# A change to a kernel

A Trainium2 kernel in Tile. Each change is traced through the code before it is run; then its result is given, and at the end why.

## The inputs

From the reference program:

~~~python
D_MODEL = 1024
BATCH = 1
SEQ = 256
DEPTH = 2
CHUNK = 64
Q_BLOCK = 128
EPS = 1e-6
GLA_HEADS = 4
GLA_DK = 64
GLA_DV = 128
GLA_RANK = 16
GLA_TAU = 16.0
DSA_HEADS = 4
DSA_HD = 128
IDX_HEADS = 8
IDX_HD = 64
TOPK_MAX = 256
DIFF_HEADS = 4
DIFF_HD = 64
BR_W = 512
N_BRANCH = 3
SIZES = [
    GLA_HEADS * GLA_DK, GLA_HEADS * GLA_DK, GLA_HEADS * GLA_DV, GLA_RANK, BR_W,
    DSA_HEADS * DSA_HD, DSA_HEADS * DSA_HD, DSA_HEADS * DSA_HD,
    IDX_HEADS * IDX_HD, IDX_HD, IDX_HEADS, BR_W,
    DIFF_HEADS * 2 * DIFF_HD, DIFF_HEADS * 2 * DIFF_HD, DIFF_HEADS * 2 * DIFF_HD, BR_W,
    N_BRANCH * D_MODEL,
]
N_IN = int(sum(SIZES))
SPLIT_AT = [int(s) for s in np.cumsum(SIZES)[:-1]]
kernel_name = "hybrid_gla_dsa_diff_chunk_causal"
F32 = jnp.float32
_drawn_inputs = setup_inputs
def setup_inputs(seed: int = 0) -> dict:
    key = jax.random.key(seed)
    ks = jax.random.split(key, 16)
    nrm = jax.random.normal
    L = DEPTH
    return {
        "x": nrm(ks[0], (BATCH, SEQ, D_MODEL), F32),
        "norm_g": 1.0 + 0.02 * nrm(ks[1], (L, D_MODEL), F32),
        "w_in": nrm(ks[2], (L, D_MODEL, N_IN), F32) * D_MODEL ** -0.5,
        "gla_wa2": nrm(ks[3], (L, GLA_RANK, GLA_HEADS * GLA_DK), F32) * GLA_RANK ** -0.5,
        "gla_ba": 1.0 + 0.1 * nrm(ks[4], (L, GLA_HEADS * GLA_DK), F32),
        "gla_norm_g": 1.0 + 0.02 * nrm(ks[5], (L, GLA_DV), F32),
        "dsa_qn_g": 1.0 + 0.02 * nrm(ks[6], (L, DSA_HD), F32),
        "dsa_kn_g": 1.0 + 0.02 * nrm(ks[7], (L, DSA_HD), F32),
        "diff_qn_g": 1.0 + 0.02 * nrm(ks[8], (L, DIFF_HD), F32),
        "diff_kn_g": 1.0 + 0.02 * nrm(ks[9], (L, DIFF_HD), F32),
        "diff_lq1": 0.1 * nrm(ks[10], (L, DIFF_HD), F32),
        "diff_lk1": 0.1 * nrm(ks[11], (L, DIFF_HD), F32),
        "diff_lq2": 0.1 * nrm(ks[12], (L, DIFF_HD), F32),
        "diff_lk2": 0.1 * nrm(ks[13], (L, DIFF_HD), F32),
        "w_br": nrm(ks[14], (L, N_BRANCH, BR_W, D_MODEL), F32) * BR_W ** -0.5,
        "w_out": nrm(ks[15], (L, D_MODEL, D_MODEL), F32) * D_MODEL ** -0.5,
    }
def setup_inputs(seed=0):
    import zlib
    import numpy as np
    out = dict(_drawn_inputs(seed))
    spreads = {}
    factors = {'gla_norm_g': 5.429,
     'dsa_qn_g': 8.0,
     'dsa_kn_g': 8.0,
     'diff_qn_g': 6.161,
     'diff_kn_g': 6.248,
     'diff_lq1': 3.288,
     'diff_lk1': 4.727,
     'diff_lq2': 8.0,
     'diff_lk2': 8.0}
    for name, (base, spread) in spreads.items():
        noise = np.random.default_rng([zlib.crc32(name.encode()), seed]).standard_normal(out[name].shape)
        drawn = base * np.exp(spread * noise) if base else spread * noise
        out[name] = __import__('jax').numpy.asarray(drawn.astype(out[name].dtype))
    for name, factor in factors.items():
        out[name] = (out[name] * factor).astype(out[name].dtype)
    return out
~~~

## The kernel

This version passes the check below. Parts that the changes do not touch are left out, as marked.

~~~python
import math
from contextlib import ExitStack
import concourse.bass as bass
import concourse.tile as tile
from concourse import mybir
from concourse._compat import with_exitstack
F32 = mybir.dt.float32
F32R = mybir.dt.float32r
BF16 = mybir.dt.bfloat16
AF = mybir.ActivationFunctionType
OP = mybir.AluOpType
AX = mybir.AxisListType.X
PSUM = bass.MemoryType.PSUM
L, T, D, BR = 2, 256, 1024, 512
P = 128
NOSYNC = mybir.DependencyInfo(mybir.DependencyClass.NoSync, mybir.DependencyReason.DATA)
CH = 512
KD8 = D // P
EPS = 1e-6
SMALL = 104
TOPK = 64
HALVES = ((slice(0, 64), slice(64, 128)), (slice(64, 128), slice(0, 64)))
NEG = -1e30
MASKED = -3.0e38
TAKEN = -3.4028234e38
COL = dict(gq=0, gk=256, gv=512, ga=1024, gz=1040, bq=1552, bk=2064, bv=2576, iq=3088, ik=3600,
           iw=3664, bz=3672, cq=4184, ck=4696, cv=5208, cz=5720, gate=6232)
PAIRS = {"A": ("gate2", "gate3"), "B": ("gate5", "gate1")}
ORDER = ["bq", "cq", "ck", "gate4", "cz", "bk", "cv", "gq", "iq", "B1", "gv", "B5", "bv", "B2", "B6", "gz", "B4",
         "A1", "A5", "B3", "bz", "gate0", "B7", "A2", "A6", "p20", "p00", "A4", "p21", "A3", "A7", "p10", "p01",
         "p11", "out00", "out10", "out01", "out11"]
NAMES = [n for c in ORDER if c[0] not in PAIRS for n in (c,)] + [n for c in PAIRS.values() for n in c]
def units_of(c):
    return 2 if c[0] == "p" or c.startswith("out") else 4
UNIT, NUNIT = {}, 0
# ... lines 36 to 38 left out
PLAN, USE = [], {}
BLOCKS = {"1": (0, 0), "2": (0, 2), "3": (1, 2)}
SUMS = {"5": "t1", "6": "t2", "4": "t4", "7": "t3"}
def plan():
    for c in ORDER:
        if c[0] not in PAIRS:
            entries = [("unit", UNIT[c] + i) for i in range(units_of(c))]
        elif c[1] in BLOCKS:
            n, a = BLOCKS[c[1]]
            entries = [("unit", UNIT[PAIRS[c[0]][n]] + a + i) for i in range(2)]
        else:
            entries = [(SUMS[c[1]], c[0], i) for i in range(2)]
        USE[c] = list(range(len(PLAN), len(PLAN) + len(entries)))
        PLAN.extend(entries)
plan()
NPLAN = len(PLAN)
SUMS_AHEAD, SUMS_ADD = {"t1": 12, "t3": 12}, 4
POOL_LO = []
def columns(*widths):
    at, res = 0, {}
    for name, w in widths:
        res[name] = (at, at + w)
        at += w
    return res, at
PK, NPK = columns(("ind", 2), ("qg", L), ("kg", L), ("dqg", L), ("dkg", L), ("glag", L * P))
PT, NPT = columns(("m0", P), ("m1", P), ("lam", L * 4 * 64))
HOLD = 3
MERGE_WAIT = 0
WARM = 12
AHEAD1 = (0, 2)
Y = dict(sm0=0, qk0=1, qk=3, dsa0=6, dec0=7, diff0=0, gla0=0, att0=6, top=1,
         blog=12, bpT=11, by=14, clog=4, cpT=2, cy=2, za=17, q2=5, st=30, go=9, sums=0)
BUFS = dict(w2=8, kp=28, w4=8, ev=2, raw=4, wt=5, ahead=21)
@with_exitstack
def trunk(ctx: ExitStack, tc: tile.TileContext, x0, x1, units, wsmall, pack, ptmp, wa2b, out):
    nc = tc.nc
    V, A, G = nc.vector, nc.scalar, nc.gpsimd
    class Tensor:
        chained, last = False, None
        def put(self, i):
            if not self.chained:
                self.last = i
            elif self.last is not None:
                tc.add_manual_dep(i.ins, self.last.ins.name, NOSYNC, reason="order")
            return i
        def matmul(self, *a, **k):
            return self.put(nc.tensor.matmul(*a, **k))
        def transpose(self, *a, **k):
            return self.put(nc.tensor.transpose(*a, **k))
    TE = Tensor()
    cp = ctx.enter_context(tc.tile_pool(name="cp", bufs=1))
    wp = ctx.enter_context(tc.tile_pool(name="wp", bufs=1))
    sp = ctx.enter_context(tc.tile_pool(name="sp", bufs=1))
    pp = ctx.enter_context(tc.tile_pool(name="pp", bufs=4, space=PSUM))
    cnt = [0]
    def nm(s):
        cnt[0] += 1
        return f"{s}_{cnt[0]}"
    def w2(shape, dt=F32, n="w2"):
        return sp.tile(shape, dt, tag="w2", bufs=BUFS["w2"], name=nm(n))
    def ev(shape, dt=F32, n="ev"):
        return sp.tile(shape, dt, tag="ev", bufs=BUFS["ev"], name=nm(n))
    def kp(shape, dt=F32, n="kp"):
        return sp.tile(shape, dt, tag="kp", bufs=BUFS["kp"], name=nm(n))
    def w4(shape, dt=F32, n="w4"):
        return sp.tile(shape, dt, tag="w4", bufs=BUFS["w4"], name=nm(n))
    def tiny(w, n="t"):
        return sp.tile([P, w], F32, tag="tiny", bufs=24, name=nm(n))
    def pj(shape, n="pj"):
        return pp.tile(shape, F32, tag="pj", bufs=4, name=nm(n))
    def at(shape, n="at"):
        return pp.tile(shape, F32, tag="at", bufs=4, name=nm(n))
    half = cp.tile([P, 16], F32, name="half")
    warm = cp.tile([P, 16], F32, name="warm")
    hTh = cp.tile([P, KD8, T], F32R, name="hTh")
    hTl = cp.tile([P, KD8, T], F32R, name="hTl")
    xe = cp.tile([P, D + P + L * KD8], F32, name="xe")
    xs = (xe[:, :D], cp.tile([P, D], F32, name="x"))
    HV = [slice(h * 512, h * 512 + 512) for h in range(2)]
    ident, gT = xe[:, D:D + P], xe[:, D + P:]
    pk = cp.tile([P, NPK], F32, name="pk")
    wah = cp.tile([P, L, 256], F32R, name="wah")
    wal = cp.tile([P, L, 256], F32R, name="wal")
    def pkc(name, a=0, b=None):
        s, e = PK[name]
        return pk[:, s + a:(e if b is None else s + b)]
    def ptc(pt, name, a=0, b=None):
        s, e = PT[name]
        return pt[:, s + a:(e if b is None else s + b)]
    class Stream:
        def __init__(self):
            self.raws, self.made, self.splits, self.after, self.sums = [], [], {}, {}, {}
        def hold(self, j, evac):
            if j in self.splits:
                for a, b in zip(self.splits[j], evac):
                    if b is not None:
                        tc.add_manual_dep(a.ins, b.ins.name, NOSYNC, reason="order")
            else:
                self.after[j] = evac
        def load(self):
            j = len(self.raws)
            l, (what, *arg) = j // NPLAN, PLAN[j % NPLAN]
            if what != "unit":
                self.raws.append(self.sums[l, "t3" if what == "t3" else "t1", *arg])
                return
            raw = wp.tile([P, 1024], F32, tag="raw", bufs=BUFS["raw"], name=nm("raw"))
            self.loaded = nc.sync.dma_start(raw, units[l * NUNIT + arg[0]])
            self.raws.append(raw)
        def add(self, l, what, pair, i):
            one, two = PAIRS[pair]
            u = l * NUNIT + (UNIT[two] + 2 if what in ("t2", "t3") else UNIT[one] + (2 if what == "t4" else 0))
            G.dma_start(self.sums[l, "t3" if what == "t3" else "t1", pair, i], units[u + i], accum_op=OP.add)
        def begin_sums(self, j):
            for what, ahead in SUMS_AHEAD.items():
                for n, adds in ((j + ahead, False), (j + ahead - SUMS_ADD, True)):
                    if n >= L * NPLAN or PLAN[n % NPLAN][0] != what:
                        continue
                    l, (_, pair, i) = n // NPLAN, PLAN[n % NPLAN]
                    if adds:
                        self.add(l, what, pair, i)
                    else:
                        t = self.sums[l, what, pair, i] = w4([P, 1024], F32, "sum")
                        order(nc.sync.dma_start(t, units[l * NUNIT + UNIT[PAIRS[pair][1]] + i]), self.loaded)
        def tiles(self):
            hi = wp.tile([P, 1024], F32R, tag="whi", bufs=BUFS["wt"], name=nm("whi"))
            lo = wp.tile([P, 1024], F32R, tag="wlo", bufs=BUFS["wt"], name=nm("wlo"))
            self.made.append((hi.rearrange("p (k n) -> p k n", k=2), lo.rearrange("p (k n) -> p k n", k=2)))
            return hi, lo
        def split(self):
            j = len(self.made)
            self.begin_sums(j)
            raw, (hi, lo) = self.raws[j], self.tiles()
            what, *arg = PLAN[j % NPLAN]
            a = A.activation(hi, raw, AF.Copy)
            if j % NPLAN in POOL_LO:
                self.splits[j] = (a,)
                for h in HV:
                    G.tensor_sub(lo[:, h], raw[:, h], hi[:, h].bitcast(F32))
            else:
                self.splits[j] = (a, V.tensor_sub(lo, raw, hi.bitcast(F32)))
            if what in ("t1", "t2"):
                self.add(j // NPLAN, "t2" if what == "t1" else "t4", *arg)
            if j in self.after:
                self.hold(j, self.after[j])
        def need(self, i, ahead=None):
            ahead = BUFS["ahead"] if ahead is None else ahead
            while len(self.made) < min(L * NPLAN, i + 1 + ahead):
                if len(self.raws) == len(self.made):
                    self.load()
                self.split()
            return self.made[i]
    ws = Stream()
    class Flow:
        def __init__(self):
            self.tasks, self.done = [], set()
        def start(self, gen, wait, need=()):
            self.tasks.append([wait, set(need), gen])
        def pump(self):
            for task in list(self.tasks):
                if not task[1] <= self.done:
                    continue
                if task[0] > 0:
                    task[0] -= 1
                    continue
                TE.chained = True
                try:
                    task[0] = next(task[2]) - 1
# ... lines 206 to 208 left out
        def until(self, marks):
            while not marks <= self.done:
                self.pump()
    flow = Flow()
    def mm3(ps, lh, ll, rh, rl, first, last):
        TE.matmul(ps, lh, rh, start=first, stop=False)
        TE.matmul(ps, lh, rl, start=False, stop=False)
        TE.matmul(ps, ll, rh, start=False, stop=last)
    def rstd(ss, n, dim):
        v, r = tiny(n, "v"), tiny(n, "r")
        G.tensor_scalar(v, ss, 1.0 / dim, EPS, op0=OP.mult, op1=OP.add)
        G.tensor_tensor(r, v, half[:, :n], op=OP.pow)
        return r
    def split(ps, shape, n, mk=None):
        mk = mk or w2
        hi, lo = mk(shape, F32R, n + "h"), mk(shape, F32R, n + "l")
        A.activation(hi, ps, AF.Copy)
        V.tensor_sub(lo, ps, hi.bitcast(F32))
        return hi, lo
    ss = [cp.tile([P, 2], F32, name=f"ss{t}") for t in range(2)]
    def order(a, b):
        tc.add_manual_dep(a.ins, b.ins.name, NOSYNC, reason="order")
    def sumsq_v(t, hf):
        junk = w2([P, 512], F32, "junk")
        xh = xs[t][:, HV[hf]]
        return V.tensor_tensor_reduce(junk, xh, xh, scale=1.0 / D, scalar=0.0, op0=OP.mult, op1=OP.add,
                               accum_out=ss[t][:, hf:hf + 1])
    def sumsq(t, hf):
        junk = w2([P, 512], BF16, "junk")
        return A.activation(junk, xs[t][:, HV[hf]], AF.Square, scale=1.0 / math.sqrt(D), accum_out=ss[t][:, hf:hf + 1])
    def norm_scale(t):
        v, r = tiny(1, "v"), tiny(1, "r")
        a = V.scalar_tensor_tensor(v, ss[t][:, 0:1], EPS, ss[t][:, 1:2], op0=OP.add, op1=OP.add)
        return r, a, G.tensor_tensor(r, v, half[:, :1], op=OP.pow)
    def norm_half(t, hf, r, on_act=False):
        ps = [at([P, 2, P], "hps") for _ in range(2)]
        h = w2([P, 512], F32, "h")
        x = xs[t][:, HV[hf]]
        a = A.activation(h, x, AF.Copy, scale=r) if on_act else V.tensor_scalar_mul(h, x, r)
        for j in range(4):
            TE.transpose(ps[j % 2][:, j // 2], h[:, j * P:(j + 1) * P], ident)
        return ps, a
    def evac(l, t, k, ps):
        tt = slice(t * P, t * P + P)
        g = gT[:, l * KD8 + k:l * KD8 + k + 1]
        src = ps[k // 4][k % 2][:, k % 4 // 2]
        return (A.activation(hTh[:, k, tt], src, AF.Copy, scale=g),
                V.scalar_tensor_tensor(hTl[:, k, tt], src, g, hTh[:, k, tt].bitcast(F32),
                                       op0=OP.mult, op1=OP.subtract))
    def norm_in(l, t):
        r, v, _ = norm_scale(t)
        if t == 0:
            ws.hold(l * NPLAN + 1, (None, v))
        ps = [norm_half(t, hf, r, t in (0,))[0] for hf in range(2)]
        for k in range(KD8):
            e = evac(l, t, k, ps)
        if t == 0:
            ws.hold(l * NPLAN + HOLD, e)
        return e
    def project(jobs):
        for ps, lhs, u, r, nk, ts in jobs:
            for i in r:
                wh, wl = ws.need(u[i])
                for kk in range(2):
                    k = 2 * i + kk
                    for t in ts:
                        mm3(ps[t], *lhs(k, t), wh[:, kk], wl[:, kk], k == 0, k == nk - 1)
                    flow.pump()
    def hT(k, t):
        return hTh[:, k, t * P:(t + 1) * P], hTl[:, k, t * P:(t + 1) * P]
    def accs(c):
        return [pj([P, CH], c) for _ in range(2)]
    def use(l, key):
        return [l * NPLAN + i for i in USE[key]]
    def proj(c, u, lhs=hT):
        ps = accs(c)
        project([(ps, lhs, u, range(len(u)), 2 * len(u), (0, 1))])
        return ps
    def proj_first(l):
        p0, p1 = accs(ORDER[0]), accs(ORDER[1])
        u0, u1 = use(l, ORDER[0]), use(l, ORDER[1])
        n = AHEAD1[l > 0]
        project([(p0, hT, u0, range(4), KD8, (0,)), (p1, hT, u1, range(n), KD8, (0,)),
                 (p0, hT, u0, range(4), KD8, (1,))])
        yield p0
        project([(p1, hT, u1, range(n), KD8, (1,)), (p1, hT, u1, range(n, 4), KD8, (0, 1))])
        yield p1
    def squares(ps, nh, dh):
        ss = tiny(nh, "ss")
        if nh == 4:
            junk = ev([P, CH], BF16, "sq")
            for h in range(nh):
                hs = slice(h * dh, h * dh + dh)
                A.activation(junk[:, hs], ps[:, hs], AF.Square, accum_out=ss[:, h:h + 1])
        else:
            sq = ev([P, CH], F32, "sq")
            A.activation(sq, ps, AF.Square)
            V.tensor_reduce(ss, sq.rearrange("p (h d) -> p h d", h=nh), axis=AX, op=OP.add)
        return rstd(ss, nh, dh)
    def plain(ps):
        n = ev([P, CH], F32, "qn")
        A.activation(n, ps, AF.Copy)
        return n
    def headnorm(ps, nh, dh):
        r = squares(ps, nh, dh)
        n = ev([P, CH], F32, "qn")
        if nh == 4:
            for h in range(nh):
                hs = slice(h * dh, h * dh + dh)
                A.activation(n[:, hs], ps[:, hs], AF.Copy, scale=r[:, h:h + 1])
        else:
            V.tensor_tensor(n.rearrange("p (h d) -> p h d", h=nh), ps.rearrange("p (h d) -> p h d", h=nh),
                            r.unsqueeze(2).to_broadcast([P, nh, dh]), op=OP.mult)
        return n
    def transposed(n):
        ps = at([P, 4, P], "qkT")
        for b in range(4):
            TE.transpose(ps[:, b], n[:, b * P:(b + 1) * P], ident)
        return ps
    def qkT(n, gain, hi, lo):
        ps = transposed(n)
        A.activation(hi, ps, AF.Copy, scale=gain)
        V.scalar_tensor_tensor(lo, ps, gain, hi.bitcast(F32), op0=OP.mult, op1=OP.subtract)
    def silu2(ps, n):
        th = ev([P, CH], F32, "th")
        A.activation(th, ps, AF.Tanh, scale=0.5)
        o = kp([P, CH], F32, n)
        V.scalar_tensor_tensor(o, th, 1.0, ps, op0=OP.add, op1=OP.mult)
        return o
    def yT(y):
        ps = at([P, 4, P], "yT")
        for b in range(4):
            TE.transpose(ps[:, b], y[:, b * P:(b + 1) * P], ident)
        return [[a[:, k] for k in range(4)] for a in split(ps, [P, 4, P], "yT", kp)]
    m01 = cp.tile([P, 2, P], F32R, name="m01")
    gains = cp.tile([P, 2 * L], F32, name="gains")
    nlam = cp.tile([P, L], F32, name="nlam")
    def constants():
        nc.sync.dma_start(pk, pack)
        pt = w4([P, NPT], F32, "pt")
        nc.sync.dma_start(pt, ptmp)
        wa = w2([P, L, 256], F32, "wa")
        nc.sync.dma_start(wa, wa2b)
        A.activation(wah, wa, AF.Copy)
# ... lines 353 to 357 left out
        for l in range(L):
            li = 0.8 - 0.6 * math.exp(-0.3 * l)
            e = tiny(2, "lame")
            for i in range(2):
                pr = sp.tile([P, 64], F32, tag="lamp", bufs=2, name=nm("lamp"))
                s = tiny(1, "lams")
                V.tensor_mul(pr, ptc(pt, "lam", (l * 4 + 2 * i) * 64, (l * 4 + 2 * i + 1) * 64),
                             ptc(pt, "lam", (l * 4 + 2 * i + 1) * 64, (l * 4 + 2 * i + 2) * 64))
                V.tensor_reduce(s, pr, axis=AX, op=OP.add)
                A.activation(e[:, i:i + 1], s, AF.Exp)
            d = tiny(1, "lamd")
            V.tensor_sub(d, e[:, 1:2], e[:, 0:1])
            V.tensor_scalar_add(nlam[:, l:l + 1], d, -li)
    idle = w2([P, CH], BF16, "idle")
    V.memset(idle, 0.0)
    ps = pj([P, CH], "idle")
    for _ in range(WARM):
        TE.matmul(ps, idle[:, :P], idle, start=True, stop=True)
    G.memset(half, -0.5)
    A.activation(warm, half, AF.Tanh)
# ... lines 378 to 383 left out
    def chain(e, ins):
        if e in last:
            order(ins, last[e])
        last[e] = ins
    wt = [ws.tiles() for _ in range(4)]
    def hi(j, h, e):
        c, dst, src = slice(512 * h, 512 * h + 512), wt[j][0], ws.raws[j]
        chain(e, A.activation(dst[:, c], src[:, c], AF.Copy) if e == "A" else G.tensor_copy(dst[:, c], src[:, c]))
    def lo(j, h, e):
        c, (a, b) = slice(512 * h, 512 * h + 512), wt[j]
        chain(e, (V if e == "V" else G).tensor_sub(b[:, c], ws.raws[j][:, c], a[:, c].bitcast(F32)))
    def scale(t):
        r, a, b = norm_scale(t)
        chain("V", a)
        chain("G", b)
        return r
    def scaled(t, r):
        res = []
        for hf in range(2):
            ps, a = norm_half(t, hf, r, hf == 1)
            chain("VA"[hf], a)
            res.append(ps)
        return res
    def evacs(t, ps, *ks):
        for k in ks:
            a, b = evac(0, t, k, ps)
            chain("A", a)
            chain("V", b)
    chain("A", sumsq(0, 0))
    chain("V", sumsq_v(0, 1))
    hi(0, 0, "A")
    hps = scaled(0, scale(0))
    hi(0, 1, "A")
    lo(0, 0, "V")
# ... lines 418 to 433 left out
    hi(3, 0, "A")
    r = scale(1)
    lo(3, 0, "V")
    hi(3, 1, "A")
    hps = scaled(1, r)
    lo(3, 1, "V")
    evacs(1, hps, *range(KD8))
    ws.hold(4, (last["A"], last["V"]))
    merged = []
    for l in range(L):
        li = 0.8 - 0.6 * math.exp(-0.3 * l)
        yTs = {}
        small = []
        bqT = [(kp([P, 4, P], F32R, "bqh"), kp([P, 4, P], F32R, "bql")) for _ in range(2)]
        bkT = (w4([P, 4, T], F32R, "bkh"), w4([P, 4, T], F32R, "bkl"))
        tts = [slice(t * P, t * P + P) for t in range(2)]
        rq = {}
        def row_scale(mark, nh, ps):
            r = rq[mark] = sp.tile([P, nh], F32, tag="rq", bufs=8, name=nm("rq"))
            G.tensor_copy(r, squares(ps, nh, CH // nh))
            return plain(ps)
        def cq_task(mark, ps, dst):
            n = row_scale(mark, 8, ps)
            yield Y["qk"]
            ps, gain = transposed(n), gains[:, L + l:L + l + 1]
            for c, (own, other) in enumerate(HALVES):
                A.activation(dst[c][own], ps[own], AF.Copy, scale=gain[own])
            for c, (own, other) in enumerate(HALVES):
                V.scalar_tensor_tensor(dst[c][other], ps[own], gain[own], dst[c][own].bitcast(F32),
                                       op0=OP.mult, op1=OP.subtract)
            flow.done.add(mark)
        def ck_task(mark, ps, tt):
            n = headnorm(ps, 8, 64)
            yield Y["qk"]
            ps, gain = transposed(n), pkc("dkg", l, l + 1)
            for c, (own, other) in enumerate(HALVES):
                A.activation(ckT[c][own, :, tt], ps[own], AF.Copy, scale=gain[own])
                V.scalar_tensor_tensor(ckT[2 + c][own, :, tt], ps[own], gain[own], ckT[c][own, :, tt].bitcast(F32),
                                       op0=OP.mult, op1=OP.subtract)
                A.activation(ckT[c][other, :, tt], ps[own], AF.Copy, scale=gain[own])
            flow.done.add(mark)
        def qk_task(mark, ps, nh, dh, gain, hi, lo):
            n = row_scale(mark, nh, ps) if mark[:2] == "bq" else headnorm(ps, nh, dh)
            yield Y["qk"]
            qkT(n, gain, hi, lo)
            flow.done.add(mark)
        smT = (sp.tile([P, T], F32R, tag="smh", bufs=1, name=nm("smh")),
               sp.tile([P, T], F32R, tag="sml", bufs=1, name=nm("sml")))
        ikT = (sp.tile([P, T], F32R, tag="ikh", bufs=1, name=nm("ikh")),
               sp.tile([P, T], F32R, tag="ikl", bufs=1, name=nm("ikl")))
        iws = sp.tile([P, 2, 8], F32, tag="iws", bufs=4, name=nm("iws"))
        def load_small():
            wsr = w4([P, KD8 * SMALL], F32, "wsr")
            nc.sync.dma_start(wsr, wsmall[l])
            for h in range(2):
                r = wsr[:, h * 4 * SMALL:(h + 1) * 4 * SMALL]
                hi, lo = (kp([P, 4 * SMALL], F32R, n) for n in ("wsh", "wsl"))
                A.activation(hi, r, AF.Copy)
                V.tensor_sub(lo, r, hi.bitcast(F32))
                small.extend([a[:, k * SMALL:(k + 1) * SMALL] for a in (hi, lo)] for k in range(4))
        def small_task():
# ... lines 495 to 497 left out
            for k in range(KD8):
                mm3(ps, *small[k], hTh[:, k], hTl[:, k], k == 0, k == KD8 - 1)
            sm = w2([P, T], F32, "sm")
            A.activation(sm[:SMALL], ps, AF.Copy)
            A.activation(ikT[0][0:64], ps[0:64], AF.Copy)
# ... lines 503 to 513 left out
        def project_T(c):
            for bp in range(2):
                ps = pj([P, 2, T], c)
                for j in range(2):
                    cb = slice((2 * bp + j) * P, (2 * bp + j + 1) * P)
                    for k in range(KD8):
                        wh, wl = ws.need(use(l, c)[k // 2])
                        mm3(ps[:, j], wh[:, k % 2, cb], wl[:, k % 2, cb], hTh[:, k], hTl[:, k], k == 0, k == KD8 - 1)
                        if k % 4 == 3:
                            flow.pump()
                yield ps
        def split_iq(ps):
            even, odd = w2([P, 2, T], F32R, "iqe"), w2([P, 2, T], F32R, "iqo")
            A.activation(even[0:64], ps[0:64], AF.Copy)
            A.activation(odd[64:P], ps[64:P], AF.Copy)
            V.tensor_sub(even[64:P], ps[0:64], even[0:64].bitcast(F32))
            V.tensor_sub(odd[0:64], ps[64:P], odd[64:P].bitcast(F32))
            return even, odd
        def dsa_index(t):
            S = (t + 1) * P
            acc = sp.tile([P, T], F32, tag="acc", bufs=2, name=nm("acc"))
            first = True
            per = CH // S
            for half_ in range(2):
                for b0 in range(0, 4, per):
                    ps = at([P, per, S], "dots")
                    for j in range(per):
                        b = b0 + j
                        q = iqT[b // 2][half_]
                        TE.matmul(ps[:, j], q[:, b % 2, tts[t]], ikT[0][:, :S], start=True, stop=False)
                        TE.matmul(ps[:, j], q[:, b % 2, tts[t]], ikT[1][:, :S], start=False, stop=True)
                    rl = w2([P, per, S], F32, "relu")
                    A.activation(rl, ps, AF.Relu)
                    for j in range(per):
                        h = 2 * (b0 + j) + half_
                        w = iws[:, t, h:h + 1]
                        if first:
                            V.tensor_scalar(acc[:, :S], rl[:, j], w, 0.0, op0=OP.mult, op1=OP.add)
                        else:
                            V.scalar_tensor_tensor(acc[:, :S], rl[:, j], w, acc[:, :S], op0=OP.mult, op1=OP.add)
                        first = False
                    yield 1
            G.memset(acc[0:64, S - 64:S], MASKED)
            work = sp.tile([P, T], F32, tag="work", bufs=2, name=nm("work"))
            src = acc
            for r in range(TOPK // 8):
                m8 = tiny(8, "m8")
                V.max(m8, src[:, :S])
                V.match_replace(work[:, :S], m8, src[:, :S], TAKEN)
                src = work
                yield Y["top"]
            ns = sp.tile([P, T], BF16, tag="ns", bufs=2, name=nm("ns"))
            nf = sp.tile([P, T], BF16, tag="nf", bufs=1, name=nm("nf"))
            V.tensor_tensor(ns[:, :S], work[:, :S], acc[:, :S], op=OP.is_equal)
            V.tensor_scalar(nf[:, :S], acc[:, :S], 0.0, 0.0, op0=OP.mult, op1=OP.not_equal)
            V.tensor_max(ns[:, :S], ns[:, :S], nf[:, :S])
            G.memset(ns[0:64, S - 64:S], 1.0)
            notsel[t] = ns
        def softmax_rows(ps, j, S, p, negm, sums, i, r):
            A.activation(p, ps[:, j], AF.Exp, bias=negm[:, i:i + 1], scale=r[:, i:i + 1], accum_out=sums[:, i:i + 1])
        def scaled_max(negm, r, ps, i):
            m = tiny(ps.shape[1], "max")
            V.tensor_reduce(m, ps, axis=AX, op=OP.max, negate=True)
            G.tensor_tensor(negm[:, i], m, r[:, i], op=OP.mult)
        def av(pT, vs, t):
            o = at([P, 4, P], "av")
            for h in range(4):
                hs = slice(h * P, h * P + P)
                for s in range(t + 1):
                    mm3(o[:, h], *pT[h][s], vs[s][0][:, hs], vs[s][1][:, hs], s == 0, s == t)
            return o
        def transposed_probs(pt, h0, per, t, pT):
            ps = at([P, per, t + 1, P], "pT")
            for j in range(per):
                for s in range(t + 1):
                    TE.transpose(ps[:, j, s], pt[:, j, s * P:(s + 1) * P], ident)
            hi, lo = split(ps, [P, per, t + 1, P], "pT")
            for j in range(per):
                pT[h0 + j] = [(hi[:, j, s], lo[:, j, s]) for s in range(t + 1)]
        def dsa_attend(t):
            S = (t + 1) * P
            per = CH // S
            sums, negm = tiny(4, "sums"), tiny(4, "negm")
            pT, prob = {}, {}
            for h0 in range(0, 4, per):
                ps = at([P, per, S], "blog")
                for j in range(per):
                    mm3(ps[:, j], bqT[t][0][:, h0 + j], bqT[t][1][:, h0 + j], bkT[0][:, h0 + j, :S],
                        bkT[1][:, h0 + j, :S], True, True)
                V.scalar_tensor_tensor(ps, notsel[t][:, :S].unsqueeze(1).to_broadcast([P, per, S]), NEG, ps,
                                       op0=OP.mult, op1=OP.add)
                scaled_max(negm, rq[f"bq{t}"], ps, slice(h0, h0 + per))
                prob[h0] = w2([P, per, S], F32, "bp")
                for j in range(per):
                    softmax_rows(ps, j, S, prob[h0][:, j], negm, sums, h0 + j, rq[f"bq{t}"])
                yield 1
            rs = tiny(4, "rs")
            V.reciprocal(rs, sums)
            for h in range(4):
                p = prob[h // per * per][:, h % per]
                A.activation(p, p, AF.Copy, scale=rs[:, h:h + 1])
            yield Y["blog"]
            for h0 in range(0, 4, per):
                ps = at([P, per, t + 1, P], "pT")
                for j in range(per):
                    for s in range(t + 1):
                        TE.transpose(ps[:, j, s], prob[h0][:, j, s * P:(s + 1) * P], ident)
                hh = slice(h0, h0 + per)
                for s in range(t + 1):
                    hi, lo = (a[:, hh, tts[t]] if s == 0 else a[:, hh] for a in bpT[s])
                    A.activation(hi, ps[:, :, s], AF.Copy)
                    V.tensor_sub(lo, ps[:, :, s], hi.bitcast(F32))
                yield 1
            flow.done.add(f"bp{t}")
        def dsa_out():
            his, los = [], []
            for hp in range(2):
                o = at([P, 2, T], "av")
                for j in range(2):
                    h = 2 * hp + j
                    hs = slice(h * P, h * P + P)
                    v = [(a[:, hs] for a in val["bv"][s]) for s in range(2)]
                    mm3(o[:, j], *v[0], *(a[:, h] for a in bpT[0]), True, False)
                    mm3(o[:, j, P:], *v[1], *(a[:, h] for a in bpT[1]), False, True)
                y = w2([P, CH], F32, "yb")
                V.scalar_tensor_tensor(y, o.rearrange("p j t -> p (j t)"), 0.5, val["bz"][hp], op0=OP.mult, op1=OP.mult)
                yield 1
                hi, lo = split(y, [P, CH], "yb", kp)
                his.append(hi.rearrange("p (j t) -> p j t", j=2))
                los.append(lo.rearrange("p (j t) -> p j t", j=2))
                yield 1
            for t in range(2):
                yTs[1, t] = [[a[h // 2][:, h % 2, tts[t]] for h in range(4)] for a in (his, los)]
                flow.done.add(f"y1{t}")
        def dsa_task():
            flow.start(dsa_out(), Y["by"], {"bp0", "bp1", "bv", "bz"})
            yield from dsa_index(0)
            flow.start(dsa_attend(0), Y["att0"], {"bq0", "bk0"})
            yield from dsa_index(1)
            flow.start(dsa_attend(1), Y["att0"], {"bq1", "bk0", "bk1"})
        def diff_task(t):
            S = (t + 1) * P
            per = CH // S
            sums, negm = tiny(8, "sums"), tiny(8, "negm")
            ratio, c1 = tiny(4, "ratio"), tiny(4, "c1")
            rc = sp.tile([P, 8], F32, tag="rc", bufs=2, name=nm("rc"))
            G.tensor_copy(rc.rearrange("p (c h) -> p c h", c=2), rq[f"cq{t}"].rearrange("p (h c) -> p c h", c=2))
            pT, prob = {}, {}
            for h0 in range(0, 4, per):
                for c in range(2):
                    i0 = c * 4 + h0
                    ps = at([P, per, S], "clog")
                    for j in range(per):
                        h = h0 + j
                        q = cqT[t][c]
                        TE.matmul(ps[:, j], q[:, h], ckT[c][:, h, :S], start=True, stop=False)
                        TE.matmul(ps[:, j], q[:, h], ckT[2 + c][:, h, :S], start=False, stop=True)
                    V.memset(ps[0:64, :, S - 64:], NEG)
                    scaled_max(negm, rc, ps, slice(i0, i0 + per))
                    p = w2([P, per, S], F32, "cp")
                    for j in range(per):
                        softmax_rows(ps, j, S, p[:, j], negm, sums, i0 + j, rc)
                    prob[h0, c] = p
                    yield 1
                hh = slice(h0, h0 + per)
                r2 = tiny(4, "r2")
                V.reciprocal(r2[:, :per], sums[:, 4 + h0:4 + h0 + per])
                V.scalar_tensor_tensor(ratio[:, hh], r2[:, :per], nlam[:, l:l + 1], sums[:, hh],
                                       op0=OP.mult, op1=OP.mult)
                V.reciprocal(c1[:, hh], sums[:, hh])
                for j in range(per):
                    V.scalar_tensor_tensor(prob[h0, 0][:, j], prob[h0, 1][:, j], ratio[:, h0 + j:h0 + j + 1],
                                           prob[h0, 0][:, j], op0=OP.mult, op1=OP.add)
            yield Y["clog"]
            for h0 in range(0, 4, per):
                transposed_probs(prob[h0, 0], h0, per, t, pT)
                yield 1
            yield Y["cpT"]
            o = av(pT, val["cv"], t)
            ss = tiny(4, "ss")
            junk = w2([P, CH], F32, "junk")
            for h in range(4):
                A.activation(junk[:, h * P:(h + 1) * P], o[:, h], AF.Square, scale=c1[:, h:h + 1],
                             accum_out=ss[:, h:h + 1])
            r = rstd(ss, 4, 128)
            f = tiny(4, "f")
            V.scalar_tensor_tensor(f, r, 0.5 * (1.0 - li), c1, op0=OP.mult, op1=OP.mult)
            y = w2([P, CH], F32, "yc")
            for h in range(4):
                hs = slice(h * P, h * P + P)
                V.scalar_tensor_tensor(y[:, hs], o[:, h], f[:, h:h + 1], val["cz"][t][:, hs], op0=OP.mult, op1=OP.mult)
            yield Y["cy"]
            yTs[2, t] = yT(y)
            flow.done.add(f"y2{t}")
        Es, kd, q2T = [], [], []
        decay = tiny(4, "decay")
        def decay_task():
            za = at([P, 2, 256], "za")
            for t in range(2):
                mm3(za[:, t], smT[0][:, tts[t]], smT[1][:, tts[t]], wah[:, l], wal[:, l], True, True)
            ab = w2([P, 2, 256], F32, "ab")
            A.activation(ab, za, AF.Abs)
            A.activation(ab, ab, AF.Exp, scale=-1.0)
            A.activation(ab, ab, AF.Ln, bias=1.0)
            la = w2([P, 2, 256], F32, "la")
            V.scalar_tensor_tensor(la, za, 0.0, ab, op0=OP.min, op1=OP.subtract)
            lah, lal = split(la, [P, 2, 256], "la")
            yield Y["za"]
            dec = at([P, 4], "dec")
            for h in range(4):
                for c in range(2):
                    TE.matmul(dec[c * 64:c * 64 + 64, h:h + 1], la[:, 1, h * 64:h * 64 + 64],
                              pkc("ind", c, c + 1), start=True, stop=True)
            A.activation(decay, dec, AF.Exp, scale=1.0 / 16.0)
            for t in range(2):
                Dp = at([P, 2, 256], "D")
                for c in range(2):
                    TE.matmul(Dp[:, c], m01[:, c], lah[:, t], start=True, stop=False)
                    TE.matmul(Dp[:, c], m01[:, c], lal[:, t], start=False, stop=True)
                E = kp([P, 2, 256], F32, "E")
                G.memset(E[64:P, 0], 0.0)
                A.activation(E[0:64, 0], Dp[0:64, 0], AF.Exp, scale=1.0 / 16.0)
                A.activation(E[:, 1], Dp[:, 1], AF.Exp, scale=1.0 / 16.0)
                Es.append(E)
                yield 1
            flow.done.add("dec")
        def gqk_task(ps_):
            q2s = []
            for t, ps in enumerate(ps_):
                q2 = kp([P, 4, 2, 64], F32, "q2")
                G.memset(q2[0:64, :, 1], 0.0)
                G.memset(q2[64:P, :, 0], 0.0)
                A.activation(q2[0:64, :, 0], ps[0:64, 0:256].rearrange("p (h d) -> p h d", h=4), AF.Copy)
                A.activation(q2[64:P, :, 1], ps[64:P, 0:256].rearrange("p (h d) -> p h d", h=4), AF.Copy)
                kf = w2([P, 4, 2, 64], F32, "kf")
                for c in range(2):
                    V.tensor_mul(kf[:, :, c], ps[:, 256:512].rearrange("p (h d) -> p h d", h=4),
                                 Es[t][:, c].rearrange("p (h d) -> p h d", h=4))
                kd.append(split(kf, [P, 4, 2, 64], "kd", kp))
                q2s.append(q2)
            yield Y["q2"]
            for t in range(2):
                qps = at([P, 4, P], "q2T")
                for h in range(4):
                    TE.transpose(qps[:, h], q2s[t][:, h].rearrange("p c d -> p (c d)"), ident)
                q2T.append(split(qps, [P, 4, P], "q2T", kp))
                yield 1
            flow.done.add("gq")
        def gla_task():
            carry = None
            S, o = [], []
            for t in range(2):
                sps = at([P, 4, P], "state")
                for h in range(4):
                    lh = kd[t][0][:, h].rearrange("p c d -> p (c d)")
                    ll = kd[t][1][:, h].rearrange("p c d -> p (c d)")
                    hs = slice(h * P, h * P + P)
                    mm3(sps[:, h], lh, ll, val["gv"][t][0][:, hs], val["gv"][t][1][:, hs], True, True)
                if t == 0:
                    carry = w2([P, 4, P], F32, "carry")
                    A.activation(carry[0:64], sps[64:P], AF.Copy)
                    A.activation(carry[64:P], sps[64:P], AF.Copy)
                    S.append(split(sps, [P, 4, P], "S"))
                else:
                    sd = w2([P, 4, P], F32, "sd")
                    V.tensor_tensor(sd, carry, decay.unsqueeze(2).to_broadcast([P, 4, P]), op=OP.mult)
                    V.tensor_tensor(sd, sps, sd, op=OP.add)
                    S.append(split(sd, [P, 4, P], "S"))
                yield 1
            ys = []
            for t in range(2):
                yield 1
                o = at([P, 4, P], "go")
                for h in range(4):
                    mm3(o[:, h], q2T[t][0][:, h], q2T[t][1][:, h], S[t][0][:, h], S[t][1][:, h], True, True)
                ss = tiny(4, "ss")
                junk = w2([P, CH], F32, "junk")
                for h in range(4):
                    A.activation(junk[:, h * P:(h + 1) * P], o[:, h], AF.Square, scale=0.125, accum_out=ss[:, h:h + 1])
                r = rstd(ss, 4, 128)
                f = tiny(4, "f")
# ... lines 795 to 815 left out
        def merge_task(n, m):
            for t in range(2):
                ps = at([P, 4, P], "mT")
                for k in range(4):
                    TE.transpose(ps[:, k], m[t][:, k * P:(k + 1) * P], ident)
                hi, lo = kp([P, 4, P], F32R, "mTh"), kp([P, 4, P], F32R, "mTl")
                merged[:] = (A.activation(hi, ps, AF.Copy, scale=0.5),
                             V.scalar_tensor_tensor(lo, ps, 0.5, hi.bitcast(F32), op0=OP.mult, op1=OP.subtract))
                mT[n, t] = (hi, lo)
                yield 1
# ... lines 826 to 841 left out
        def rows(a):
            return a.rearrange("p (k n) -> p k n", k=4)
        def block(i, j):
            return [a[:, 4 * j:4 * j + 4, tts[i]] for a in (hTh, hTl)]
        S4 = []
        def sums_task():
            f32 = [[a.bitcast(F32) for a in block(i, j)] for i, j in ((0, 0), (0, 1), (1, 0), (1, 1))]
            a11, a12, a21, a22 = f32
            def made(f):
                S4.append(split(f, [P, 4, P], "s",
                                lambda shape, dt, n: sp.tile(shape, dt, tag="s4", bufs=8, name=nm(n))))
            def difference(a, b):
                f, e = w2([P, 4, P], F32, "sf"), w2([P, 4, P], F32, "se")
                V.tensor_sub(f, a[0], b[0])
                V.tensor_sub(e, a[1], b[1])
                V.tensor_add(f, f, e)
                return f
# ... lines 859 to 869 left out
        class Pair:
            def __init__(self, name):
                self.name, self.c = name, {}
            def tile(self, i, j):
                self.c[i, j] = th[int(PAIRS[self.name][j][4]), i] = kp([P, CH], F32, "gate")
                return self.c[i, j]
            def product(self, q):
                lhs = dict(zip("1234567", (block(0, 0), block(0, 1), S4[2], block(1, 1), S4[0], S4[1], S4[3])))[q]
                ps = pj([P, CH], "q" + q)
                for i, u in enumerate(use(l, self.name + q)):
                    wh, wl = ws.need(u)
                    for kk in range(2):
                        k = 2 * i + kk
                        mm3(ps, lhs[0][:, k], lhs[1][:, k], wh[:, kk], wl[:, kk], k == 0, k == 3)
                    flow.pump()
                return ps
            def step(self, q):
                if q == "1":
                    for i, j in ((0, 1), (0, 0), (1, 1), (1, 0)):
                        self.tile(i, j)
# ... lines 890 to 1006 left out
    def unit(w):
        n, m = w.shape
        return w.reshape(2, P, m).transpose(1, 0, 2).reshape(P, 2 * m)
# ... lines 1010 to 1031 left out
    def put(name, a):
        dst, (s, e) = (pack, PK[name]) if name in PK else (ptmp, PT[name])
        dst[:, s:e] = a
# ... lines 1035 to 1052 left out
def kernel(**inputs):
# ... lines 1054 to 1058 left out
    for name, a in _lay_out(inputs).items():
        a = np.ascontiguousarray(a)
        arrays[f"in_{name}"] = a
        args.append(nc.dram_tensor(f"in_{name}", a.shape, mybir.dt.from_np(a.dtype), kind="ExternalInput").ap())
    out = nc.dram_tensor("out", (T, D), F32, kind="ExternalOutput").ap()
# ... lines 1064 to 1068 left out
~~~

## The check

Each version is built for the chip and then run in the instruction-level simulator with its race detector on. The run must end, and the outputs must be finite and agree with the reference within bounds. A version can fail by a data race, a semaphore race, a deadlock, NaN or inf, wrong values, a read of memory that it has not written, or a refusal by the build. The simulator fills memory that was never written with NaN and refuses most reads of bytes that still belong to an earlier tile. Tile gives a tile its slot at its first write; tiles of one tag take their slots in the order in which the code first writes them, while other ready work may be reordered; a deadlock over slots is found when the kernel is built. The race detector takes semaphore waits and drains, with what follows from them, as order. Queue order serves between TensorE's matmuls and transposes, except in the row-tile case below; on another engine it does not order a compute instruction's write after an earlier compute instruction's read, whatever the distance. It also counts as data races, when nothing orders them, two engines on one PSUM bank and 32-partition quadrant, reads included; two matmuls from different row tiles of one tiling mode into one bank and quadrant; and two Pool instructions in which different Q7 cores both read or both write the same 16 partitions, the cores being counted from each operand's start partition. A wait on an engine's compute instruction covers its earlier compute instructions. Most reads of SBUF or PSUM bytes last written under another tensor's name are refused, padding included.

## Change 1, to the kernel above

~~~diff
--- before.py
+++ after.py
@@ -68,7 +68,7 @@
 AHEAD1 = (0, 2)
 Y = dict(sm0=0, qk0=1, qk=3, dsa0=6, dec0=7, diff0=0, gla0=0, att0=6, top=1,
          blog=12, bpT=11, by=14, clog=4, cpT=2, cy=2, za=17, q2=5, st=30, go=9, sums=0)
-BUFS = dict(w2=8, kp=28, w4=8, ev=2, raw=4, wt=5, ahead=21)
+BUFS = dict(w2=8, kp=26, w4=8, ev=2, raw=4, wt=5, ahead=21)
 @with_exitstack
 def trunk(ctx: ExitStack, tc: tile.TileContext, x0, x1, units, wsmall, pack, ptmp, wa2b, out):
     nc = tc.nc
@@ -293,32 +293,15 @@
         yield p0
         project([(p1, hT, u1, range(n), KD8, (1,)), (p1, hT, u1, range(n, 4), KD8, (0, 1))])
         yield p1
-    def squares(ps, nh, dh):
+    def headnorm(ps, nh, dh):
+        sq = ev([P, CH], F32, "sq")
+        A.activation(sq, ps, AF.Square)
         ss = tiny(nh, "ss")
-        if nh == 4:
-            junk = ev([P, CH], BF16, "sq")
-            for h in range(nh):
-                hs = slice(h * dh, h * dh + dh)
-                A.activation(junk[:, hs], ps[:, hs], AF.Square, accum_out=ss[:, h:h + 1])
-        else:
-            sq = ev([P, CH], F32, "sq")
-            A.activation(sq, ps, AF.Square)
-            V.tensor_reduce(ss, sq.rearrange("p (h d) -> p h d", h=nh), axis=AX, op=OP.add)
-        return rstd(ss, nh, dh)
-    def plain(ps):
+        V.tensor_reduce(ss, sq.rearrange("p (h d) -> p h d", h=nh), axis=AX, op=OP.add)
+        r = rstd(ss, nh, dh)
         n = ev([P, CH], F32, "qn")
-        A.activation(n, ps, AF.Copy)
-        return n
-    def headnorm(ps, nh, dh):
-        r = squares(ps, nh, dh)
-        n = ev([P, CH], F32, "qn")
-        if nh == 4:
-            for h in range(nh):
-                hs = slice(h * dh, h * dh + dh)
-                A.activation(n[:, hs], ps[:, hs], AF.Copy, scale=r[:, h:h + 1])
-        else:
-            V.tensor_tensor(n.rearrange("p (h d) -> p h d", h=nh), ps.rearrange("p (h d) -> p h d", h=nh),
-                            r.unsqueeze(2).to_broadcast([P, nh, dh]), op=OP.mult)
+        V.tensor_tensor(n.rearrange("p (h d) -> p h d", h=nh), ps.rearrange("p (h d) -> p h d", h=nh),
+                        r.unsqueeze(2).to_broadcast([P, nh, dh]), op=OP.mult)
         return n
     def transposed(n):
         ps = at([P, 4, P], "qkT")
@@ -447,13 +430,8 @@
         bqT = [(kp([P, 4, P], F32R, "bqh"), kp([P, 4, P], F32R, "bql")) for _ in range(2)]
         bkT = (w4([P, 4, T], F32R, "bkh"), w4([P, 4, T], F32R, "bkl"))
         tts = [slice(t * P, t * P + P) for t in range(2)]
-        rq = {}
-        def row_scale(mark, nh, ps):
-            r = rq[mark] = sp.tile([P, nh], F32, tag="rq", bufs=8, name=nm("rq"))
-            G.tensor_copy(r, squares(ps, nh, CH // nh))
-            return plain(ps)
         def cq_task(mark, ps, dst):
-            n = row_scale(mark, 8, ps)
+            n = headnorm(ps, 8, 64)
             yield Y["qk"]
             ps, gain = transposed(n), gains[:, L + l:L + l + 1]
             for c, (own, other) in enumerate(HALVES):
@@ -473,7 +451,7 @@
                 A.activation(ckT[c][other, :, tt], ps[own], AF.Copy, scale=gain[own])
             flow.done.add(mark)
         def qk_task(mark, ps, nh, dh, gain, hi, lo):
-            n = row_scale(mark, nh, ps) if mark[:2] == "bq" else headnorm(ps, nh, dh)
+            n = headnorm(ps, nh, dh)
             yield Y["qk"]
             qkT(n, gain, hi, lo)
             flow.done.add(mark)
@@ -569,12 +547,8 @@
             V.tensor_max(ns[:, :S], ns[:, :S], nf[:, :S])
             G.memset(ns[0:64, S - 64:S], 1.0)
             notsel[t] = ns
-        def softmax_rows(ps, j, S, p, negm, sums, i, r):
-            A.activation(p, ps[:, j], AF.Exp, bias=negm[:, i:i + 1], scale=r[:, i:i + 1], accum_out=sums[:, i:i + 1])
-        def scaled_max(negm, r, ps, i):
-            m = tiny(ps.shape[1], "max")
-            V.tensor_reduce(m, ps, axis=AX, op=OP.max, negate=True)
-            G.tensor_tensor(negm[:, i], m, r[:, i], op=OP.mult)
+        def softmax_rows(ps, j, S, p, negm, sums, i):
+            A.activation(p, ps[:, j], AF.Exp, bias=negm[:, i:i + 1], accum_out=sums[:, i:i + 1])
         def av(pT, vs, t):
             o = at([P, 4, P], "av")
             for h in range(4):
@@ -602,16 +576,16 @@
                         bkT[1][:, h0 + j, :S], True, True)
                 V.scalar_tensor_tensor(ps, notsel[t][:, :S].unsqueeze(1).to_broadcast([P, per, S]), NEG, ps,
                                        op0=OP.mult, op1=OP.add)
-                scaled_max(negm, rq[f"bq{t}"], ps, slice(h0, h0 + per))
+                V.tensor_reduce(negm[:, h0:h0 + per], ps, axis=AX, op=OP.max, negate=True)
                 prob[h0] = w2([P, per, S], F32, "bp")
                 for j in range(per):
-                    softmax_rows(ps, j, S, prob[h0][:, j], negm, sums, h0 + j, rq[f"bq{t}"])
+                    softmax_rows(ps, j, S, prob[h0][:, j], negm, sums, h0 + j)
                 yield 1
             rs = tiny(4, "rs")
             V.reciprocal(rs, sums)
             for h in range(4):
                 p = prob[h // per * per][:, h % per]
-                A.activation(p, p, AF.Copy, scale=rs[:, h:h + 1])
+                V.tensor_scalar_mul(p, p, rs[:, h:h + 1])
             yield Y["blog"]
             for h0 in range(0, 4, per):
                 ps = at([P, per, t + 1, P], "pT")
@@ -656,8 +630,6 @@
             per = CH // S
             sums, negm = tiny(8, "sums"), tiny(8, "negm")
             ratio, c1 = tiny(4, "ratio"), tiny(4, "c1")
-            rc = sp.tile([P, 8], F32, tag="rc", bufs=2, name=nm("rc"))
-            G.tensor_copy(rc.rearrange("p (c h) -> p c h", c=2), rq[f"cq{t}"].rearrange("p (h c) -> p c h", c=2))
             pT, prob = {}, {}
             for h0 in range(0, 4, per):
                 for c in range(2):
@@ -669,10 +641,10 @@
                         TE.matmul(ps[:, j], q[:, h], ckT[c][:, h, :S], start=True, stop=False)
                         TE.matmul(ps[:, j], q[:, h], ckT[2 + c][:, h, :S], start=False, stop=True)
                     V.memset(ps[0:64, :, S - 64:], NEG)
-                    scaled_max(negm, rc, ps, slice(i0, i0 + per))
+                    V.tensor_reduce(negm[:, i0:i0 + per], ps, axis=AX, op=OP.max, negate=True)
                     p = w2([P, per, S], F32, "cp")
                     for j in range(per):
-                        softmax_rows(ps, j, S, p[:, j], negm, sums, i0 + j, rc)
+                        softmax_rows(ps, j, S, p[:, j], negm, sums, i0 + j)
                     prob[h0, c] = p
                     yield 1
                 hh = slice(h0, h0 + per)
~~~

### Trace

1. The hunks in order.
   - `BUFS`: `kp` goes from 28 to 26. Only the slot count of tag `kp` is touched, about 2 KiB per partition per slot.
   - `squares`, `plain` and the two-way `headnorm` become one `headnorm`. It uses `ev` tiles `sq` and `n`, `tiny` tiles `ss`, `v` and `r`, and the projection bank `ps`.
   - `rq` and `row_scale` go, with tag `rq`. `cq_task` calls `headnorm(ps, 8, 64)`.
   - `qk_task` always calls `headnorm(ps, nh, dh)`.
   - `softmax_rows` loses `scale=`; `scaled_max` goes, with its `tiny` tile `m`.
   - `dsa_attend`: the reduce writes `negm[:, h0:h0 + per]`, and the `rs` scaling moves to VectorE.
   - `diff_task`: `rc` and its copy go; the reduce writes `negm[:, i0:i0 + per]`.

2. SBUF space. Two `kp` slots fewer free 4 KiB. Tags `rq` (8 slots) and `rc` (2 slots) vanish. Tag `ev` has slots of the largest tile, [P, 512] F32, in both versions, and the BF16 `junk` used the same slots. Nothing grows, so space cannot run out.

3. Slots of `kp`. Question: can 26 slots bring a cycle that 28 did not?
   - Printed users per layer: `bqT` 4; `wsh`/`wsl` 4; `E` 2; `q2` 2; `kd` 4; `q2T` 4; `yb` split 4; `yT` of `y2` 2 per t; `mTh`/`mTl` 2 per (n, t); gate tiles 4 per pair; plus `silu2` outputs.
   - Not all are alive together. `wsh`/`wsl` end with the small projection. `q2` ends at its transposes, `E` at the multiplications into `kf` and whatever else reads it, and `kd` at the state matmuls.
   - The `bqT` pair at t = 0 is first written in `qk_task`, not at its `kp(...)` call, and its last readers are the `blog` matmuls.
   - A cycle would need a first write waiting on a tile whose last reader comes later in the chain of that write. The peak depends on where the values of `val` and the gates are made, which is partly left out. The printed lines form no total and show no cycle. This risk stays open but has no printed support.

4. Does the rest of the diff lengthen the life of any `kp` tile? `bqT` is written by `qkT` after the same `yield Y["qk"]`, and read by the same `mm3` calls. `cq_task` writes `dst` after the same yield. The generators yield the same number of times, since every removed line lies between yields. So the issue order of `kp` first writes is unchanged, and only the count differs.

5. Tag `ev`, two slots. `headnorm` takes `sq`, then `n`, as `squares` followed by `plain` did. `sq` is read by the reduce and is then free; `n` is written after `r` exists and is read by the four transposes. On the next call `sq` can take the slot of the previous `sq` where that is free, and the new `n`, written after the reduce has read that `sq`, can take its slot in turn; the readers of the earlier `n` are the transposes in a task resumed after `Y["qk"]`. That is the same order of two `ev` tiles per call; for nh = 4 `sq` now has a reader, the reduce, but the reduce needs no later `ev` tile, so likely no new cycle arises.

6. Tag `tiny`, 24 slots of at most 8 floats here. `headnorm` takes `ss`, `v`, `r` in that order. Formerly, for `bq` and `cq`, `r` died at the `G.tensor_copy` into `rq`; now it dies at the multiplication into `n` on VectorE. Each `scaled_max` tile is gone: 2 for `dsa_attend(1)`, 4 for `diff_task(1)`. Pressure falls, and no task holds a `tiny` across a yield that it did not hold before.

7. Arithmetic of the b branch. Before, q entered unnormalised and the logits were multiplied by r inside Exp, with bias −max·r. Now n = q·r per head, gain is applied per transposed partition, and the logits arrive already scaled.
   - r does not depend on the column inside a head, so r·(q·k) = (r·q)·k. `negm` is −max of those logits because of `negate=True`, and Exp has the default scale 1.
   - The largest exponent is 0, so each `sums` entry is at least about 1.
   - A masked column is `notsel * NEG + ps`, about −1e30, and its Exp is 0 with no inf.
   - Both forms carry q as hi and lo parts.

8. Arithmetic of the c branch. `rq` held 8 scales in order (h c) and `rc` put them in order (c h). Now `headnorm(ps, 8, 64)` divides each of the eight 64-wide groups directly. Block h of the transpose has c = 0 in partitions 0–63 and c = 1 in 64–127, which `HALVES` follows. The index i0 = c·4 + h0 covers `negm` columns 0–7: for t = 0 (S = 128, per = 4) the slices are 0:4 and 4:8; for t = 1 (per = 2) they are 0:2, 4:6, 2:4, 6:8. All eight are written before `softmax_rows` reads them. The reorder is no longer needed.

9. Shapes and legality. For nh = 4, dh = 128, `sq` viewed as [P, 4, 128] reduces to `ss` [P, 4]; for nh = 8 it is [P, 8, 64]. The product takes `ps` from PSUM and `r` from SBUF, so one tensor input is in PSUM; the Trainium skill allows VectorE at most one. `n` lies in SBUF. The reduces over `ps` [P, per, S] read PSUM on VectorE and write fp32 to SBUF. No GpSimd instruction touches PSUM. The `rs` multiplication takes a [P, 1] fp32 pointer scalar, and its output is exactly its input, so no partial overlap arises.

10. Order. `ps` is read by ScalarE Square, then by VectorE, in one bank. Could the two overlap? VectorE's product needs `r`, which needs `ss`, which needs `sq`, so a data chain separates them. In `dsa_attend` the VectorE masking, the VectorE reduce and the ScalarE Exp chain through `ps` and `negm`. `rs` comes from VectorE `reciprocal` and feeds VectorE; the Trainium skill's page on VectorE says that a same-engine read of such a scalar needs a semaphore, and Tile generates it from the tracked tiles.

11. Names. `rq`, `rc`, `plain`, `squares`, `row_scale` and `scaled_max` have no remaining printed use; both `softmax_rows` callers drop the argument. The task signatures `cq_task(mark, ps, dst)` and `qk_task(mark, ps, nh, dh, gain, hi, lo)` are unchanged, so their callers in left-out lines still fit.

12. Weighing. The values agree algebraically, the operands are legal, and each read has a writer. The riskiest new access is `V.tensor_tensor(n..., ps..., r...)` reading the projection bank after ScalarE; its dependence through `ss` and `rstd` closes it. The one open item is whether 26 `kp` slots cover the unseen peak; if not, the build would report a deadlock. The forecast is a pass, with that deadlock as the main alternative.

Verdict before the run: it passes the check (chance of passing: 83 in 100).

### Result

The version deadlocked.

~~~text
DeadlockException: Deadlock detected!
Tile gate_410_1665 (needed by I-2019, InstTensorTensor from kernel.py::867) is waiting for a slot of tag 'kp' of pool 'sp' (bufs=26); all of that tag's slots are held by bqh_37_214, bql_38_215, bvh_483_1978, bvh_485_1982, bvl_484_1979, bvl_486_1983, gate_231_861, gate_232_863, gate_409_1664, gate_411_1666, gvh_441_1807, gvh_443_1811, gvl_442_1808, gvl_444_1812, kdh_364_1424, kdh_368_1436, kdl_365_1425, kdl_369_1437, q2Th_399_1612, q2Th_405_1642, q2Tl_400_1613, q2Tl_406_1643, yTh_386_1530, yTh_402_1633, yTl_387_1531, yTl_403_1634.
Tile q4_533_2181 (needed by I-2189, InstMatmult from kernel.py::85) is waiting for a slot of tag 'pj' of pool 'pp' (bufs=4); all of that tag's slots are held by gz_509_2074, gz_510_2075, q2_487_1986, q6_497_2021.
Tile raw_461_1875 (needed by I-1876, InstDMACopy from kernel.py::145) is waiting for a slot of tag 'raw' of pool 'wp' (bufs=4); all of that tag's slots are held by raw_435_1781, raw_446_1816, raw_450_1831, raw_456_1850.
Tile whi_428_1733 (needed by I-1735, InstActivation from kernel.py::172) is waiting for a slot of tag 'whi' of pool 'wp' (bufs=5); all of that tag's slots are held by whi_373_1452, whi_414_1669, whi_417_1681, whi_422_1696, whi_425_1714.
If the tiles on a line above must be live at the same time, raise bufs= for their tag or give some of them another tag.
  line 1036, in kernel: with tile.TileContext(nc, schedule_with_timeline_sim=True) as tc:
~~~

## Trying a fix

Step 3's open item is the fault: with `kp=26`, 26 tiles hold every slot, gate_409 and gate_411 included, and gate_410 waits at I-2019. `Pair.step` makes four tiles, so gate_410 and likely gate_412 need two more. The `BUFS` line must supply 28.

~~~diff
--- before.py
+++ after.py
@@ -69,5 +69,5 @@
 Y = dict(sm0=0, qk0=1, qk=3, dsa0=6, dec0=7, diff0=0, gla0=0, att0=6, top=1,
          blog=12, bpT=11, by=14, clog=4, cpT=2, cy=2, za=17, q2=5, st=30, go=9, sums=0)
-BUFS = dict(w2=8, kp=26, w4=8, ev=2, raw=4, wt=5, ahead=21)
+BUFS = dict(w2=8, kp=28, w4=8, ev=2, raw=4, wt=5, ahead=21)
 @with_exitstack
 def trunk(ctx: ExitStack, tc: tile.TileContext, x0, x1, units, wsmall, pack, ptmp, wa2b, out):
~~~

With 28 slots, `gate_410` fits beside the 26 holders, so the q accumulators can drain and q4_533 gets a bank. The other three waits should then clear. The cost is 4 KiB per partition, which the passing kernel also spent with `rq` and `rc` on top. The new `headnorm` keeps the order of `kp` writes. The remaining risk is a value or ordering fault in the rewritten normalisation that the build error hid; steps 7 to 10 support it. Chance of passing: 93 in 100.

The patched version passed the check.

The pass confirms that 28 slots suffice with the rest of the change kept; the patched version was not run on a chip. The patch cures the fault and gives up only the two saved `kp` slots. The cause's "must supply 28" goes beyond the run: 27 was not tried. That `gate_412` also lacked a slot is inferred from the order in `Pair.step`, as "likely" says. The lines that write the gate tiles are left out. The message also names another remedy, a different tag for some of the tiles, which was not tried.

## Why change 1 failed

A tag's `bufs` has to cover the tiles that must be live together, and Tile finds a shortage of slots when the kernel is built. In the kernel before the change, `kp=28` in `BUFS` gave that room. The order of the first writes gave no protection of its own: with the same rewrite of `headnorm`, 26 slots deadlock and 28 pass.

On a chip. The build stops while the instructions are being ordered, so no program exists and nothing reaches a chip.

The trace in hindsight. Step 3 asked the right question and then closed without a count of the tiles alive together; its remark that the risk had no printed support was too strong. Its list gave `kd` 4, `q2T` 4 and gate tiles 4 per pair, but left out the `gv` and `bv` pairs. `gla_task` reads `val["gv"][t][0]` and `[1]`, and `dsa_out` reads `val["bv"][s]` in the same way, four tiles each. The printed code does not show which tag these tiles take, so the total could not be settled before the run, but they belonged in the estimate. The message shows all eight among the holders of `kp`, with two gate tiles, `gate_231` and `gate_232`, from earlier code.

`ORDER` puts `gv`, `B5`, `bv`, `B2`, `B6`, `gz`, `B4` in a row. The state matmuls read `kd` together with `val["gv"]`, and `q2T` is read after them. These tiles therefore press on the same stretch as the gate tiles of pair B, with `yT` and one `bqT` pair still to be added.

Step 4 was right that the issue order of first writes is unchanged, but that says nothing about a lowered count. Step 12 named this deadlock as the alternative and ranked it too low. Step 8's remark that all eight columns of `negm` are written before `softmax_rows` reads them holds only slice by slice: each pass of the loop writes its own slice and then reads it, which is enough.

To carry over. When a change lowers `bufs` for a tag shared by many long-lived tiles, list the tiles alive at the busiest stretch of the issue order and compare the count with the new number. A larger count only makes a first write wait; it is a deadlock when none of the holders can be released until that write has been made. An unchanged order of first writes does not show that fewer slots suffice.
